# Hybrid layer: gated retention and linear recurrence, normalised and projected

A Trainium2 kernel in Tile, and a series of changes to it. Each change is traced through the code, then its result is given.

The first phase multiplies the gain-scaled, transposed input by the columns of `w_in` with a seven-product block scheme (`P1` to `P7`), each fp32 operand split into an fp32r high and low part and each 128-row step of a product run as three matmuls. `Runner` walks 20 `Quad` objects, and short closures in `fillers` (convolution, gates, scan, rotation) are popped between the products. Intermediate results go to DRAM tiles: `l_d` holds the recurrence output, `qk_d`, `v_d` and `g_d` feed the retention, and `o_d` receives its two halves from `flip`. The output projection runs two passes over `l_d` and two over `o_d`, while the retention pieces are popped from `fillers` twice per `unit_o` in the first three passes. Dependencies tracked on every tile, in the order in which the code issues the accesses, and a fixed number of slots per tag order everything.

## The inputs

The reference program's inputs, by name, type and shape:

~~~text
x: float32 [1, 1024, 1024]
norm_in_g: float32 [1024]
w_in: float32 [1024, 6144]
conv_w: float32 [4, 1024]
conv_b: float32 [1024]
gate_a_w: float32 [8, 128, 128]
gate_a_b: float32 [8, 128]
gate_x_w: float32 [8, 128, 128]
gate_x_b: float32 [8, 128]
lru_lambda: float32 [1024]
w_out: float32 [2048, 1024]
norm_out_g: float32 [1024]
~~~

## The kernel

This version passes the check below.

~~~python
import math
from contextlib import ExitStack
import numpy as np
import concourse.bass as bass
import concourse.tile as tile
from concourse import mybir
from concourse._compat import with_exitstack
F32 = mybir.dt.float32
F32R = mybir.dt.float32r
I32 = mybir.dt.int32
AF = mybir.ActivationFunctionType
ALU = mybir.AluOpType
P = 128
T = 1024
D = 1024
NT = T // P
NK = D // P
H = 8
HD = 128
EPS = 1e-6
CONV = 4
LRU_C = 8.0
C_Q, C_K, C_V, C_G, C_XL, C_GL = (i * 1024 for i in range(6))
RSQRT_MAGIC = 1597463007.0
PAR_GIN, PAR_CW, PAR_CB, PAR_BA, PAR_BX, PAR_LAM = 0, 8, 40, 48, 56, 64
PAR_N = 72
def decay_logs():
    h = np.arange(H, dtype=np.float32)
    return np.log1p(-np.exp2(-5.0 - h)).astype(np.float64)
@with_exitstack
def hybrid_layer(
    ctx: ExitStack,
    tc: tile.TileContext,
    x: bass.AP,
    xT: bass.AP,
    par: bass.AP,
    w_in: bass.AP,
    gate_w: bass.AP,
    w_out: bass.AP,
    g_out: bass.AP,
    cst: bass.AP,
    ident_in: bass.AP,
    mask_in: bass.AP,
    rot_t: bass.AP,
    rot_n: bass.AP,
    out: bass.AP,
):
    nc = tc.nc
    pe, act, dve, pool, sp = nc.tensor, nc.scalar, nc.vector, nc.gpsimd, nc.sync
    log_g = decay_logs()
    gamma_c = [float(np.float32(math.exp(P * log_g[h]))) for h in range(H)]
    HALF = D // 2
    TH = T // 2
    DRAM = bass.MemoryType.DRAM
    def pool_on(side, name, bufs):
        return tc.tile_pool(name=name, bufs=bufs, side=side, reuse_waits="tile")
    const = ctx.enter_context(tc.tile_pool(name="const", bufs=1, side="left"))
    small = ctx.enter_context(tc.tile_pool(name="small", bufs=4, side="left"))
    ps_p = ctx.enter_context(tc.tile_pool(name="ps_p", bufs=8, space=bass.MemoryType.PSUM))
    dram = ctx.enter_context(tc.tile_pool(name="dram", bufs=1, space=DRAM))
    def psum():
        return ps_p.tile([P, 512], F32, name="pp", tag="pp")
    def rsqrt(v, n):
        i = small.tile([P, n], I32, name="rs_i", tag=f"rs_i{n}")
        y = small.tile([P, n], F32, name="rs_y", tag=f"rs_y{n}")
        s = small.tile([P, n], F32, name="rs_s", tag=f"rs_s{n}")
        dve.tensor_scalar(out=i, in0=v.bitcast(I32), scalar1=1, scalar2=None,
                          op0=ALU.logical_shift_right)
        dve.tensor_scalar(out=y.bitcast(I32), in0=i, scalar1=-1.0, scalar2=RSQRT_MAGIC,
                          op0=ALU.mult, op1=ALU.add)
        for _ in range(3):
            dve.scalar_tensor_tensor(out=s, in0=y, scalar=-0.5, in1=v, op0=ALU.mult, op1=ALU.mult)
            dve.tensor_tensor(out=s, in0=s, in1=y, op=ALU.mult)
            dve.scalar_tensor_tensor(out=y, in0=s, scalar=1.5, in1=y, op0=ALU.add, op1=ALU.mult)
        return y
    def rsqrt_act(v, n):
        y = small.tile([P, n], F32, name="rs_y", tag=f"rs_y{n}")
        s = small.tile([P, n], F32, name="rs_s", tag=f"rs_s{n}")
        act.activation(out=s, in_=v, func=AF.Sqrt)
        dve.reciprocal(out=y, in_=s)
        dve.scalar_tensor_tensor(out=s, in0=y, scalar=-0.5, in1=v, op0=ALU.mult, op1=ALU.mult)
        dve.tensor_tensor(out=s, in0=s, in1=y, op=ALU.mult)
        dve.scalar_tensor_tensor(out=y, in0=s, scalar=1.5, in1=y, op0=ALU.add, op1=ALU.mult)
        return y
    def split(src, hi, lo):
        act.copy(out=hi, in_=src)
        dve.tensor_tensor(out=lo, in0=src, in1=hi.bitcast(F32), op=ALU.subtract)
    def mm3(ps, lhs, rhs, first, last):
        (lh, ll), (rh, rl) = lhs, rhs
        for j, (a, b) in enumerate(((lh, rh), (lh, rl), (ll, rh))):
            pe.matmul(ps, a, b, start=first and j == 0, stop=last and j == 2,
                      skip_group_check=True)
    NAMES = ("P1", "P2", "P6", "P5", "P7", "P4", "P3")
    class Parts:
        def __init__(self, pool, tag="w"):
            self.hi, self.lo = [[pool.tile([P, 2, 512], F32R, name=tag + n, tag=tag)
                                 for _ in range(2)] for n in "hl"]
        def put(self, i, src):
            split(src, self.hi[i], self.lo[i])
        def put_row(self, k, src):
            split(src, *self.row(k))
        def row(self, k):
            return self.hi[k // 2][:, k % 2], self.lo[k // 2][:, k % 2]
        def token(self, k, t):
            return tuple(a[:, t * P:(t + 1) * P] for a in self.row(k))
    par_sb = const.tile([P, PAR_N], F32, name="par_sb")
    sp.dma_start(out=par_sb, in_=par)
    ss = const.tile([P, NT], F32, name="ss")
    ms = const.tile([P, NT], F32, name="ms")
    rstd = const.tile([P, NT], F32, name="rstd")
    rstd_b = const.tile([P, T], F32, name="rstd_b")
    cst_sb = const.tile([P, 2 * H], F32, name="cst_sb")
    ident = const.tile([P, P], F32, name="ident")
    v_d = dram.tile([2, NT, P, 512], F32, name="v_d")
    qk_d = dram.tile([2, NT, P, 2, 4, P], F32, name="qk_d")
    g_d = dram.tile([2, NT, P, 4, P], F32, name="g_d")
    o_d = dram.tile([NT, P, 2, 4, P], F32, name="o_d")
    l_d = dram.tile([8, P, T], F32, name="l_d")
    s_stack = ExitStack()
    xs_pool = {n: s_stack.enter_context(pool_on("right", "s" + n, 4)) for n in NAMES}
    slabs = s_stack.enter_context(pool_on("right", "slabs", 9))
    raw = s_stack.enter_context(pool_on("right", "raw", 2))
    sums = s_stack.enter_context(pool_on("right", "sums", 2))
    xs, xr = {}, {}
    def load_x(name, pl, tag, kh, th, each=None):
        xr[name] = []
        for i in range(2):
            a = pl.tile([P, 2, 512], F32, name="x" + name, tag=tag)
            for j in range(2):
                k = kh * 4 + i * 2 + j
                sp.dma_start(out=a[:, j], in_=xT[k * P:(k + 1) * P, th * TH:(th + 1) * TH])
                gain = par_sb[:, PAR_GIN + k:PAR_GIN + k + 1]
                if each:
                    dve.tensor_scalar(out=a[:, j], in0=a[:, j], scalar1=gain, scalar2=None,
                                      op0=ALU.mult)
                    each(2 * i + j, a[:, j])
                else:
                    act.activation(out=a[:, j], in_=a[:, j], func=AF.Copy, scale=gain)
            xr[name].append(a)
    def combine(out, a, b, op):
        for o, x_, y_ in zip(out, a, b):
            dve.tensor_tensor(out=o, in0=x_, in1=y_, op=op)
    def x_parts(name, src):
        xs[name] = Parts(xs_pool[name])
        for i in range(2):
            xs[name].put(i, src[i])
    def token_rms(pl, tag):
        for t in range(NT):
            def f(t=t):
                xt = pl.tile([P, T], F32, name="xt", tag=tag)
                sp.dma_start(out=xt, in_=x[t * P:(t + 1) * P, :])
                act.activation(out=xt, in_=xt, func=AF.Square, accum_out=ss[:, t:t + 1])
            yield f
        def g():
            dve.tensor_scalar(out=ms, in0=ss, scalar1=1.0 / D, scalar2=EPS, op0=ALU.mult, op1=ALU.add)
            for js in (slice(0, 4), slice(4, 8)):
                dve.tensor_copy(out=rstd[:, js], in_=rsqrt(ms[:, js], 4))
        yield g
    def make_rstd_b():
        ones = sums.tile([P, P], F32, name="ones", tag="sum")
        dve.memset(ones, 1.0)
        for th in range(2):
            diag = raw.tile([P, 4, P], F32, name="diag", tag="raw")
            dve.tensor_tensor(out=diag, in0=ident.unsqueeze(1).to_broadcast([P, 4, P]),
                              in1=rstd[:, 4 * th:4 * th + 4].unsqueeze(2).to_broadcast([P, 4, P]),
                              op=ALU.mult)
            ps = psum()
            pe.matmul(ps, ones, diag.rearrange("p a b -> p (a b)"), start=True, stop=True)
            act.copy(out=rstd_b[:, th * 512:(th + 1) * 512], in_=ps)
    lam = par_sb[:, PAR_LAM:PAR_LAM + 8]
    c1 = const.tile([P, 8], F32, name="c1")
    c2 = const.tile([P, 8], F32, name="c2")
    def decay_exponent():
        sp_a = const.tile([P, 8], F32, name="sp_a")
        sp_b = const.tile([P, 8], F32, name="sp_b")
        sp_c = const.tile([P, 8], F32, name="sp_c")
        act.activation(out=sp_a, in_=lam, func=AF.Abs)
        act.activation(out=sp_a, in_=sp_a, func=AF.Exp, scale=-1.0)
        dve.tensor_scalar(out=sp_b, in0=sp_a, scalar1=2.0, scalar2=None, op0=ALU.add)
        dve.reciprocal(out=sp_b, in_=sp_b)
        dve.tensor_tensor(out=sp_a, in0=sp_a, in1=sp_b, op=ALU.mult)
        dve.tensor_tensor(out=sp_b, in0=sp_a, in1=sp_a, op=ALU.mult)
        dve.tensor_scalar(out=sp_c, in0=sp_b, scalar1=2.0 / 17.0, scalar2=None, op0=ALU.mult)
        for j in range(15, 1, -2):
            dve.scalar_tensor_tensor(out=sp_c, in0=sp_c, scalar=2.0 / j, in1=sp_b,
                                     op0=ALU.add, op1=ALU.mult)
        dve.scalar_tensor_tensor(out=sp_c, in0=sp_c, scalar=2.0, in1=sp_a, op0=ALU.add, op1=ALU.mult)
        dve.tensor_scalar(out=sp_b, in0=lam, scalar1=-1.0, scalar2=0.0, op0=ALU.mult, op1=ALU.max)
        dve.tensor_tensor(out=sp_b, in0=sp_b, in1=sp_c, op=ALU.add)
        dve.tensor_scalar(out=c1, in0=sp_b, scalar1=-LRU_C, scalar2=None, op0=ALU.mult)
        dve.tensor_scalar(out=c2, in0=sp_b, scalar1=-2.0 * LRU_C, scalar2=None, op0=ALU.mult)
    def v_phase():
        with pool_on("left", "vb", 6) as vb, pool_on("left", "vo", 10) as vo:
            bw, c, todo = {}, {}, []
            def half():
                return vo.tile([P, 512], F32, name="vo", tag="vo")
            def load(kh, ch, pl, tag, each=None):
                r = []
                for i in range(2):
                    a = pl.tile([P, 2, 512], F32, name="bt", tag=tag)
                    r0 = kh * HALF + i * 256
                    for j in range(2):
                        sp.dma_start(out=a[:, j], in_=w_in[r0 + j * P:r0 + (j + 1) * P,
                                                           C_V + ch * HALF:C_V + (ch + 1) * HALF])
                    r.append(a)
                return r
            def w_parts(name, src):
                bw[name] = Parts(slabs)
                for i in range(2):
                    bw[name].put(i, src[i])
            def product(name, ps, t, first, last, ks=range(4)):
                for k in ks:
                    mm3(ps, xs[name].token(k, t), bw[name].row(k), first and k == 0, last and k == 3)
            def fill():
                f = todo.pop(0) if todo else None
                if f:
                    f()
            def snap(n, t, ps):
                c[n, t] = half()
                act.copy(out=c[n, t], in_=ps)
            def put(n, t, ps, op, hf, th):
                a = c.pop((n, t))
                dve.tensor_tensor(out=a, in0=ps, in1=a, op=op)
                sp.dma_start(out=v_d[hf, 4 * th + t], in_=a)
            A = [psum() for _ in range(4)]
            xs["P1"], bw["P1"] = Parts(xs_pool["P1"]), Parts(slabs)
            xr["A11"] = [xs_pool["P3"].tile([P, 2, 512], F32, name="xA11", tag="w") for _ in range(2)]
            b11 = [vb.tile([P, 2, 512], F32, name="bt", tag="bt") for _ in range(2)]
            for k in range(4):
                xa, ba = xr["A11"][k // 2][:, k % 2], b11[k // 2][:, k % 2]
                sp.dma_start(out=xa, in_=xT[k * P:(k + 1) * P, :TH])
                sp.dma_start(out=ba, in_=w_in[k * P:(k + 1) * P, C_V:C_V + HALF])
                dve.tensor_scalar(out=xa, in0=xa, scalar1=par_sb[:, PAR_GIN + k:PAR_GIN + k + 1],
                                  scalar2=None, op0=ALU.mult)
                bw["P1"].put_row(k, ba)
                xs["P1"].put_row(k, xa)
            for k in range(4):
                for t in range(4):
                    product("P1", A[t], t, True, False, [k])
            b21 = load(1, 0, vb, "bt")
            load_x("A12", xs_pool["P4"], "w", 1, 0)
            w_parts("P2", b21)
            x_parts("P2", xr["A12"])
            for t in range(4):
                snap("c11", t, A[t])
            load_x("A21", xs_pool["P4"], "w", 0, 1)
            b12 = load(0, 1, vb, "bt")
            load_x("A22", sums, "sum", 1, 1)
            b22 = load(1, 1, raw, "raw")
            combine(b11, b11, b12, ALU.add)
            w_parts("P5", b11)
            s1 = [xs_pool["P3"].tile([P, 2, 512], F32, name="xS1", tag="w") for _ in range(2)]
            combine(s1, xr["A21"], xr["A22"], ALU.subtract)
            x_parts("P5", s1)
            for t in range(4):
                ps = psum()
                product("P2", ps, t, True, True)
                put("c11", t, ps, ALU.add, 0, 0)
                fill()
            E = [psum() for _ in range(4)]
            for t in range(4):
                product("P5", E[t], t, True, False)
                fill()
            combine(b11, b11, b22, ALU.add)
            w_parts("P6", b11)
            s3 = xr["A21"]
            combine(s3, xr["A11"], s3, ALU.subtract)
            s2 = xr["A11"]
            combine(s2, s1, s2, ALU.subtract)
            x_parts("P6", s2)
            sp.dma_start(out=cst_sb, in_=cst)
            sp.dma_start(out=ident, in_=ident_in)
            todo.extend(token_rms(vb, "bt"))
            for t in range(4):
                product("P6", A[t], t, False, False)
                snap("c12", t, A[t])
                fill()
            combine(b12, b12, b22, ALU.add)
            w_parts("P7", b12)
            x_parts("P7", s3)
            for t in range(4):
                product("P7", A[t], t, False, False)
                snap("c22", t, A[t])
                put("c22", t, E[t], ALU.subtract, 1, 1)
                fill()
            w_parts("P3", b22)
            s4 = xr["A12"]
            combine(s4, s2, s4, ALU.add)
            x_parts("P3", s4)
            b21 = load(1, 0, vb, "bt")
            combine(b11, b11, b21, ALU.add)
            w_parts("P4", b11)
            x_parts("P4", xr["A22"])
            todo.append(make_rstd_b)
            for t in range(4):
                product("P3", E[t], t, False, True)
                put("c12", t, E[t], ALU.subtract, 1, 0)
                fill()
            for t in range(4):
                product("P4", A[t], t, False, True)
                a = half()
                act.copy(out=a, in_=A[t])
                sp.dma_start(out=v_d[0, 4 + t], in_=a)
                fill()
            while todo:
                fill()
            decay_exponent()
    v_phase()
    class Quad:
        def __init__(self, col, pool_c, tag, post, halves=False):
            self.col, self.pool_c, self.tag, self.post = col, pool_c, tag, post
            self.order = "p (kh k) (h j c) -> p kh k j h c" if halves else \
                "p (kh k) (j h c) -> p kh k j h c"
        def load(self):
            r = raw.tile([P, 8, 256], F32, name="wraw", tag="raw")
            for kh in range(2):
                sp.dma_start(out=r[:, 4 * kh:4 * kh + 4],
                             in_=w_in[kh * HALF:(kh + 1) * HALF, self.col:self.col + 256]
                             .rearrange("(k p) c -> p k c", p=P))
            b = r.rearrange(self.order, kh=2, j=2, h=2)
            self.b = [[b[:, kh, :, j] for j in range(2)] for kh in range(2)]
            self.w = {}
        def pair(self):
            return [slabs.tile([P, 2, 4, 2, 64], F32R, name="wq", tag="w") for _ in range(2)]
        def put(self, name, h, l):
            h, l = [a.rearrange("p k h c -> p k (h c)") for a in (h, l)]
            self.w[name] = lambda k: (h[:, k], l[:, k])
        def prep1(self):
            (b11, b12), (b21, b22) = self.b
            s = slabs.tile([P, 2, 4, 2, 64], F32R, name="w11", tag="w")
            split(b11, s[:, 0], s[:, 1])
            self.put("P1", s[:, 0], s[:, 1])
            self.t24 = sums.tile([P, 2, 4, 2, 64], F32, name="t24", tag="sum")
            self.t13 = sums.tile([P, 2, 4, 2, 64], F32, name="t13", tag="sum")
            dve.tensor_tensor(out=self.t13[:, 0], in0=b11, in1=b12, op=ALU.add)
            dve.tensor_tensor(out=self.t24[:, 0], in0=self.t13[:, 0], in1=b22, op=ALU.add)
        def prep2(self):
            (b11, b12), (b21, b22) = self.b
            h, l = self.pair()
            for j, b in enumerate((b21, b22)):
                act.copy(out=h[:, j], in_=b)
            for j, (b, n) in enumerate(((b21, "P2"), (b22, "P3"))):
                dve.tensor_tensor(out=l[:, j], in0=b, in1=h[:, j].bitcast(F32), op=ALU.subtract)
                self.put(n, h[:, j], l[:, j])
            dve.tensor_tensor(out=self.t24[:, 1], in0=self.t24[:, 0], in1=b21, op=ALU.add)
        def prep3(self):
            (b11, b12), (b21, b22) = self.b
            h, l = self.pair()
            split(self.t24, h, l)
            self.put("P6", h[:, 0], l[:, 0])
            self.put("P4", h[:, 1], l[:, 1])
            dve.tensor_tensor(out=self.t13[:, 1], in0=b12, in1=b22, op=ALU.add)
        def prep4(self):
            h, l = self.pair()
            split(self.t13, h, l)
            self.put("P5", h[:, 0], l[:, 0])
            self.put("P7", h[:, 1], l[:, 1])
        def mm(self, name, ps, first, last):
            for k in range(4):
                mm3(ps, self.w[name](k), xs[name].row(k), first and k == 0, last and k == 3)
        def p1(self):
            self.cx, self.cy = [self.pool_c.tile([P, T], F32, name="c" + n, tag=self.tag)
                                for n in "xy"]
            self.A = psum()
            self.mm("P1", self.A, True, False)
            act.copy(out=self.cx[:, :TH], in_=self.A)
        def p2(self):
            ps = psum()
            self.mm("P2", ps, True, True)
            c = self.cx[:, :TH]
            dve.tensor_tensor(out=c, in0=ps, in1=c, op=ALU.add)
        def p6(self):
            self.mm("P6", self.A, False, False)
            act.copy(out=self.cy[:, :TH], in_=self.A)
        def p5(self):
            self.E = psum()
            self.mm("P5", self.E, True, False)
        def p7(self):
            self.mm("P7", self.A, False, False)
            c = self.cy[:, TH:]
            act.copy(out=c, in_=self.A)
            dve.tensor_tensor(out=c, in0=self.E, in1=c, op=ALU.subtract)
        def p4(self):
            self.mm("P4", self.A, False, True)
            act.copy(out=self.cx[:, TH:], in_=self.A)
        def p3(self):
            self.mm("P3", self.E, False, True)
            c = self.cy[:, :TH]
            dve.tensor_tensor(out=c, in0=self.E, in1=c, op=ALU.subtract)
    fillers = []
    def fill():
        if fillers:
            f = fillers.pop(0)
            if f:
                f()
    class Runner:
        def __init__(self, quads):
            self.q, self.i = quads, 0
            quads[0].load()
            for f in (quads[0].prep1, quads[0].prep2, quads[0].prep3, quads[0].prep4):
                f()
            quads[0].p1()
        def step(self):
            q = self.q[self.i]
            n = self.q[self.i + 1] if self.i + 1 < len(self.q) else None
            if n:
                n.load()
            q.p2()
            fill()
            q.p6()
            if n:
                n.prep1()
            fill()
            q.p5()
            fill()
            q.p7()
            if n:
                n.prep2()
            fill()
            if n:
                n.p1()
                n.prep3()
                fill()
            q.p4()
            fill()
            q.p3()
            if n:
                n.prep4()
            fill()
            q.post(q)
            self.i += 1
    def col(base, b):
        return par_sb[:, base + b:base + b + 1]
    ph_stack = ExitStack()
    gwp = ctx.enter_context(pool_on("left", "gwp", 1))
    w4 = ph_stack.enter_context(pool_on("left", "w4", 10))
    def big(dt=F32, name="big"):
        return w4.tile([P, T], dt, name=name, tag="w4")
    def post_gr(p):
        def gate(h, c):
            dve.tensor_tensor(out=c, in0=c, in1=rstd_b, op=ALU.mult)
            act.activation(out=c, in_=c, func=AF.Silu)
            sp.dma_start(out=g_d[h // 4, :, :, h % 4].rearrange("n p c -> p n c"),
                         in_=c.rearrange("p (n c) -> p n c", n=NT))
        def post(q):
            for i, c in enumerate((q.cx, q.cy)):
                fillers.append(lambda i=i, c=c: gate(2 * p + i, c))
        return post
    lru = {}
    def lru_conv(b, c):
        cw = [col(PAR_CW + 3 * b + j, b) for j in range(CONV)]
        def tap(d):
            dve.scalar_tensor_tensor(out=xc[:, d:], in0=c[:, :T - d], scalar=cw[3 - d],
                                     in1=xc[:, d:], op0=ALU.mult, op1=ALU.add)
        def first():
            nonlocal xc
            dve.tensor_tensor(out=c, in0=c, in1=rstd_b, op=ALU.mult)
            xc = big(name="xc")
            act.activation(out=xc, in_=c, func=AF.Identity, scale=cw[3], bias=col(PAR_CB, b))
            tap(1)
        def rest():
            tap(2)
            tap(3)
        def parts():
            xh, xl = big(F32R, "xh"), big(F32R, "xlo")
            split(xc, xh, xl)
            lru[b] = xc, xh, xl
        xc = None
        return [first, rest, parts]
    def lru_gates(gw, b):
        xc, xh, xl = lru[b]
        r, y = big(name="r"), big(name="y")
        o = (b % 2) * 256
        for dst, w, bias in ((r, o, PAR_BA), (y, o + P, PAR_BX)):
            for th in range(2):
                s = slice(th * 512, (th + 1) * 512)
                ps = psum()
                mm3(ps, tuple(gw[:, i, w:w + P] for i in range(2)), (xh[:, s], xl[:, s]), True, True)
                act.activation(out=dst[:, s], in_=ps, func=AF.Sigmoid, bias=col(bias, b))
        dve.tensor_tensor(out=y, in0=y, in1=xc, op=ALU.mult)
        lru[b] = r, y
    def lru_decay(bs):
        for b in bs:
            r, y = lru[b]
            a = big(name="a")
            act.activation(out=a, in_=r, func=AF.Exp, scale=c1[:, b:b + 1])
            act.activation(out=r, in_=r, func=AF.Exp, scale=c2[:, b:b + 1])
            act.activation(out=r, in_=r, func=AF.Relu, scale=-1.0, bias=1.0)
            lru[b] = r, y, a
    def lru_root(bs):
        for b in bs:
            act.activation(out=lru[b][0], in_=lru[b][0], func=AF.Sqrt)
    def lru_scan(b):
        r, y, a = lru[b]
        dve.tensor_tensor(out=y, in0=y, in1=r, op=ALU.mult)
        dve.tensor_tensor_scan(out=y, data0=a, data1=y, initial=0.0, op0=ALU.mult, op1=ALU.add)
    def lru_gated(b, g):
        y = lru.pop(b)[1]
        dve.tensor_tensor(out=y, in0=y, in1=g[b], op=ALU.mult)
        sp.dma_start(out=l_d[b], in_=y)
    def lru_quads():
        quads = []
        for p in range(4):
            bs = (2 * p, 2 * p + 1)
            g, gw = {}, []
            def gate_w_parts(p=p, gw=gw):
                gr = sums.tile([P, 2, 512], F32, name="graw", tag="sum")
                sp.dma_start(out=gr[:, 0], in_=gate_w[:, 512 * p:512 * p + 512])
                gw.append(gwp.tile([P, 2, 512], F32R, name="gw", tag="gw"))
                split(gr[:, 0], gw[0][:, 0], gw[0][:, 1])
            def post_x(q, bs=bs, gw=gw, gate_w_parts=gate_w_parts):
                x0, x1 = lru_conv(bs[0], q.cx), lru_conv(bs[1], q.cy)
                fillers.extend(x0 + [
                    gate_w_parts, x1[0], lambda: lru_gates(gw[0], bs[0]), *x1[1:], None, None,
                    lambda: lru_gates(gw[0], bs[1]), lambda: lru_decay(bs), lambda: lru_root(bs), lambda: lru_scan(bs[0]),
                    lambda: lru_scan(bs[1])])
            def post_g(q, bs=bs, g=g):
                def gate(b, c):
                    dve.tensor_tensor(out=c, in0=c, in1=rstd_b, op=ALU.mult)
                    act.activation(out=c, in_=c, func=AF.Silu)
                    g[b] = c
                for b, c in zip(bs, (q.cx, q.cy)):
                    fillers.extend([lambda b=b, c=c: gate(b, c), lambda b=b: lru_gated(b, g)])
            quads.append(Quad(C_XL + 256 * p, w4, "w4", post_x))
            quads.append(Quad(C_GL + 256 * p, w4, "w4", post_g))
            quads.append(Quad(C_G + 256 * p, w4, "w4", post_gr(p)))
        return quads
    rot = []
    def load_rot():
        for j in range(2):
            r = big(name="rot")
            sp.dma_start(out=r, in_=rot_t[:, j])
            dve.tensor_tensor(out=r, in0=r, in1=rstd_b, op=ALU.mult)
            rot.append(r)
    def post_qk(p, j):
        def turn(cx, cy):
            if not rot:
                load_rot()
            cos, sin = rot
            t = [big(name="t") for _ in range(2)]
            dve.tensor_tensor(out=t[0], in0=cy, in1=sin, op=ALU.mult)
            dve.tensor_tensor(out=t[1], in0=cx, in1=sin, op=ALU.mult)
            return t
        def post(q):
            t, cs = [], (q.cx, q.cy)
            def rest(d):
                c = cs[d]
                dve.tensor_tensor(out=c, in0=c, in1=rot[0], op=ALU.mult)
                dve.tensor_tensor(out=c, in0=c, in1=t[d], op=(ALU.subtract, ALU.add)[d])
                for i in range(2):
                    h = 2 * p + i
                    sp.dma_start(out=qk_d[h // 4, :, 64 * d:64 * d + 64, j, h % 4]
                                 .rearrange("n p c -> p n c"),
                                 in_=c[64 * i:64 * i + 64].rearrange("p (n c) -> p n c", n=NT))
            fillers.extend([lambda: t.extend(turn(*cs)), lambda: rest(0), lambda: rest(1)])
        return post
    def qk_quads():
        return [Quad((C_Q, C_K)[j] + 256 * p, w4, "w4", post_qk(p, j), halves=True)
                for p in range(4) for j in range(2)]
    lq = lru_quads()
    run = Runner(lq + qk_quads())
    while run.i < len(run.q):
        run.step()
    early = raw.tile([P, 2, 2, 512], F32, name="early", tag="raw")
    for j in range(2):
        row = D + (4 + 2 * j) * P
        sp.dma_start(out=early[:, j], in_=w_out[row:row + 256, 0:512].rearrange("(k p) c -> p k c", p=P))
    s_stack.close()
    op = {n: ctx.enter_context(pool_on("right", n, k)) for n, k in (
        ("wraw", 3), ("y0", 2), ("wo", 10), ("qkc", 4), ("yl", 14), ("vc", 4), ("h", 8))}
    def slab(row, col, r=None):
        if r is None:
            r = op["wraw"].tile([P, 2, 512], F32, name="wor", tag="wor")
            sp.dma_start(out=r, in_=w_out[row:row + 256, col:col + 512]
                         .rearrange("(k p) c -> p k c", p=P))
        hi, lo = [op["wo"].tile([P, 2, 512], F32R, name="wo", tag="wo") for _ in range(2)]
        split(r, hi, lo)
        return [(hi[:, j], lo[:, j]) for j in range(2)]
    def group(row0, col, ks=range(0, NK, 2)):
        return [a for k in ks for a in slab(row0 + k * P, col)]
    last_load = [None]
    def y_tile(src, t):
        pl = "yl" if t else "y0"
        r = op["wraw"].tile([P, NK, P], F32, name="yraw", tag="wor")
        last_load[0] = sp.dma_start(out=r, in_=src)
        hi, lo = [op[pl].tile([P, NK, P], F32R, name="yt", tag=pl) for _ in range(2)]
        split(r, hi, lo)
        return hi, lo
    hres = []
    for t in range(NT):
        r = op["h"].tile([P, T], F32, name="h", tag="h")
        hres.append(r)
    def unit_o(ps, y, wg, cols, fills=True):
        for k in range(NK):
            mm3(ps, tuple(a[:, k] for a in y), tuple(a[:, cols] for a in wg[k]), k == 0, k == NK - 1)
            if fills and k in (3, 7):
                fill()
    yl = {}
    def load_yl(t):
        yl[t] = y_tile(l_d[:, :, t * P:(t + 1) * P].rearrange("k p c -> p k c"), t)
    def load_yr(t):
        yl[t] = y_tile(o_d[t].rearrange("p f h c -> p (f h) c"), t)
    load_yl(0)
    w_o = group(D, 0, (0, 2))
    for j in range(2):
        w_o += slab(None, None, early[:, j])
    load_yl(1)
    act.activation(out=small.tile([P, 1], F32, name="root", tag="root"), in_=rstd[:, 0:1],
                   func=AF.Sqrt)
    while fillers:
        fill()
    ph_stack.close()
    ph_next = {}
    ret = ctx.enter_context(ExitStack())
    mask_sb = gwp.tile([P, H, P], F32, name="mask", tag="gw")
    sp.dma_start(out=mask_sb, in_=mask_in)
    for name, n in (("kn", 2), ("sm", 2), ("gch", 3), ("st", 4),
                    ("yn", 2), ("ot", 2)):
        ph_next[name] = ret.enter_context(pool_on("left", name, n))
    ph_next["qkc"], ph_next["vc"] = op["qkc"], op["vc"]
    fin = ctx.enter_context(pool_on("left", "fin", 1))
    junkp = ctx.enter_context(pool_on("left", "junk", 2))
    def heads(f):
        for h in range(4):
            f(h, slice(h * P, (h + 1) * P))
    class Retention:
        def __init__(self, hf):
            self.hf = hf
            self.mask = mask_sb[:, 4 * hf:4 * hf + 4]
            self.st = None
            self.sm, self.qk, self.v, self.kn, self.g = {}, {}, {}, {}, {}
        def load(self, n):
            self.qk[n] = ph_next["qkc"].tile([P, 2, 512], F32, name="qkc", tag="qkc")
            sp.dma_start(out=self.qk[n],
                         in_=qk_d[self.hf, n].rearrange("p j h c -> p j (h c)"))
            self.v[n] = ph_next["vc"].tile([P, 512], F32, name="vc", tag="vc")
            sp.dma_start(out=self.v[n], in_=v_d[self.hf, n])
            act.activation(out=self.v[n], in_=self.v[n], func=AF.Copy, scale=rstd[:, n:n + 1])
            self.g[n] = ph_next["gch"].tile([P, 512], F32, name="gch", tag="gch")
            sp.dma_start(out=self.g[n], in_=g_d[self.hf, n].rearrange("p h c -> p (h c)"))
        def scores(self, n):
            if n == 0:
                self.load(0)
            if n + 1 < NT:
                self.load(n + 1)
            q, k = self.qk[n][:, 0], self.qk[n][:, 1]
            psc = psum()
            heads(lambda h, hs: pe.matmul(psc[:, hs], k[:, hs], q[:, hs], start=True, stop=True))
            sm = ph_next["sm"].tile([P, 4, P], F32, name="sm", tag="sm")
            dve.tensor_tensor(out=sm, in0=psc.rearrange("p (h q) -> p h q", h=4), in1=self.mask,
                              op=ALU.mult)
            self.sm[n] = sm
            if n + 1 < NT:
                pk = psum()
                heads(lambda h, hs: pe.transpose(pk[:, hs], k[:, hs], ident))
                kn = ph_next["kn"].tile([P, 512], F32, name="kn", tag="kn")
                z = 4 * self.hf
                heads(lambda h, hs: act.activation(out=kn[:, hs], in_=pk[:, hs], func=AF.Copy,
                                                   scale=cst_sb[:, z + h:z + h + 1]))
                self.kn[n] = kn
        def state(self, n):
            self.st_next = None
            if n + 1 == NT:
                return
            pkv = psum()
            kn, vn = self.kn.pop(n), self.v[n]
            heads(lambda h, hs: pe.matmul(pkv[:, hs], kn[:, hs], vn[:, hs], start=True, stop=True))
            new = ph_next["st"].tile([P, 4, P], F32, name="st", tag="st")
            if self.st is None:
                act.copy(out=new.rearrange("p h e -> p (h e)"), in_=pkv)
            else:
                heads(lambda h, hs: dve.scalar_tensor_tensor(
                    out=new[:, h], in0=self.st[:, h], scalar=gamma_c[4 * self.hf + h],
                    in1=pkv[:, hs], op0=ALU.mult, op1=ALU.add))
            self.st_next = new
        def out(self, n):
            hf, q, vn, sm, st = self.hf, self.qk.pop(n)[:, 0], self.v.pop(n), self.sm.pop(n), self.st
            po = psum()
            for h in range(4):
                hs = slice(h * P, (h + 1) * P)
                if st is not None:
                    pe.matmul(po[:, hs], q[:, hs], st[:, h], start=True, stop=False)
                pe.matmul(po[:, hs], sm[:, h], vn[:, hs], start=st is None, stop=True)
            stats = small.tile([P, 4, 6], F32, name="stats", tag="stats")
            mv = small.tile([P, 4, 2], F32, name="mv", tag="mv")
            heads(lambda h, hs: dve.bn_stats(out=stats[:, h], in_=po[:, hs]))
            heads(lambda h, hs: dve.bn_aggr(out=mv[:, h], in_=stats[:, h]))
            ve = small.tile([P, 4], F32, name="ve", tag="ve")
            dve.tensor_tensor(out=ve, in0=mv[:, :, 1], in1=cst_sb[:, H + 4 * hf:H + 4 * hf + 4],
                              op=ALU.add)
            rs = rsqrt_act(ve, 4)
            yn = ph_next["yn"].tile([P, 512], F32, name="yn", tag="yn")
            nb = small.tile([P, 4], F32, name="nb", tag="nb")
            dve.scalar_tensor_tensor(out=nb, in0=mv[:, :, 0], scalar=-1.0, in1=rs, op0=ALU.mult,
                                     op1=ALU.mult)
            heads(lambda h, hs: act.activation(out=yn[:, hs], in_=po[:, hs], func=AF.Identity,
                                               scale=rs[:, h:h + 1], bias=nb[:, h:h + 1]))
            self.yn = yn
            self.st = self.st_next
        def flip(self, n):
            py, yn = psum(), self.yn
            heads(lambda h, hs: pe.transpose(py[:, hs], yn[:, hs], ident))
            ot = ph_next["ot"].tile([P, 512], F32, name="ot", tag="ot")
            dve.tensor_tensor(out=ot, in0=py, in1=self.g.pop(n), op=ALU.mult)
            sp.dma_start(out=o_d[n, :, self.hf].rearrange("p h c -> p (h c)"), in_=ot)
    def pieces(a, b):
        def first(r, n):
            if n < NT:
                r.scores(n)
            if n:
                r.flip(n - 1)
        f = []
        for n in range(NT + 1):
            m = n - 1
            f.append(lambda n=n: first(a, n))
            if m >= 0:
                f.append(lambda m=m: first(b, m))
            if n < NT:
                f.append(lambda n=n: (a.state(n), a.out(n)))
            if m >= 0:
                f.append(lambda m=m: (b.state(m), b.out(m)))
        return f + [None, lambda: first(b, NT)]
    p_a, p_b, *rest = pieces(Retention(0), Retention(1))
    rest[0], rest[1] = rest[1], rest[0]
    fillers.extend([None, None, p_a, None, p_b] + rest)
    for dh in range(2):
        cols = slice(dh * HALF, (dh + 1) * HALF)
        w_cur = w_o
        nxt = (D, HALF) if dh == 0 else (0, 0)
        if dh == 1:
            w_o = group(*nxt, (0,))
        for t in range(NT):
            if dh == 0 and 0 < t < NT - 1:
                load_yl(t + 1)
            if dh == 0 and t == 2:
                w_o = group(*nxt, (0,))
            ps = psum()
            unit_o(ps, yl[t], w_cur, slice(0, HALF))
            r = hres[t][:, cols]
            with tc.issue_after(last_load[0].ins):
                sp.dma_start(out=r, in_=x[t * P:(t + 1) * P, cols])
            dve.tensor_tensor(out=r, in0=ps, in1=r, op=ALU.add)
            if dh == 1 and 0 < t < NT - 2:
                load_yr(t - 1)
            if t == NT - 2:
                w_o += group(*nxt, (2, 4, 6))
    gain2 = fin.tile([P, T], F32, name="gain2")
    sp.dma_start(out=gain2, in_=g_out.partition_broadcast(P))
    dve.tensor_tensor(out=gain2, in0=gain2, in1=gain2, op=ALU.add)
    ssum = const.tile([P, NT, 2], F32, name="ssum")
    def square(dst, src):
        junk = junkp.tile([P, 512], F32, name="junk", tag="junk")
        act.activation(out=junk[:, :src.shape[-1]], in_=src, func=AF.Square, accum_out=dst)
    w_cur, w_o = w_o, group(0, HALF, (0,))
    for t in range(NT):
        if t == 4:
            while fillers:
                fill()
        if t in (0, 2, 4):
            load_yr(t // 2 + 5)
        elif t == NT - 2:
            w_o += group(0, HALF, (2, 4, 6))
        ps = psum()
        unit_o(ps, yl[t], w_cur, slice(0, HALF))
        r = hres[t][:, :HALF]
        m = ssum[:, t, 0:1]
        dve.tensor_tensor(out=r, in0=ps, in1=r, op=ALU.add)
        square(m, r)
        dve.tensor_scalar(out=m, in0=m, scalar1=1.0 / D, scalar2=EPS, op0=ALU.mult, op1=ALU.add)
        dve.tensor_tensor(out=r, in0=r, in1=gain2[:, :HALF], op=ALU.mult)
    for t in range(NT):
        r = hres[t][:, HALF:]
        mean, part = ssum[:, t, 0:1], ssum[:, t, 1:2]
        cuts = [0, HALF] if t < NT - 1 else [0, HALF // 2, HALF]
        for c0, c1_ in zip(cuts, cuts[1:]):
            ps = psum()
            unit_o(ps[:, :c1_ - c0], yl[t], w_o, slice(c0, c1_), False)
            dve.tensor_tensor(out=r[:, c0:c1_], in0=ps[:, :c1_ - c0], in1=r[:, c0:c1_], op=ALU.add)
            square(part, r[:, c0:c1_])
            if c1_ < HALF:
                dve.scalar_tensor_tensor(out=mean, in0=part, scalar=1.0 / D, in1=mean,
                                         op0=ALU.mult, op1=ALU.add)
                part = small.tile([P, 1], F32, name="part", tag="part")
        v = small.tile([P, 1], F32, name="v", tag="v")
        root = small.tile([P, 1], F32, name="root", tag="root")
        half = small.tile([P, 1], F32, name="half", tag="half")
        act.activation(out=root, in_=part, func=AF.Sqrt, scale=1.0 / D, bias=mean)
        dve.scalar_tensor_tensor(out=v, in0=part, scalar=1.0 / D, in1=mean,
                                 op0=ALU.mult, op1=ALU.add)
        dve.reciprocal(out=half, in_=root)
        dve.scalar_tensor_tensor(out=v, in0=v, scalar=half, in1=root, op0=ALU.mult, op1=ALU.add)
        dve.reciprocal(out=half, in_=v)
        rows = slice(t * P, (t + 1) * P)
        act.activation(out=hres[t][:, :HALF], in_=hres[t][:, :HALF], func=AF.Copy, scale=half)
        sp.dma_start(out=out[rows, :HALF], in_=hres[t][:, :HALF])
        dve.scalar_tensor_tensor(out=r, in0=r, scalar=half, in1=gain2[:, HALF:],
                                 op0=ALU.mult, op1=ALU.mult)
        sp.dma_start(out=out[rows, HALF:], in_=r)
def shape_constants():
    f32 = np.float32
    inv_freq = f32(10000.0) ** (-np.arange(0, HD, 2, dtype=f32) / f32(HD))
    ang = np.arange(T, dtype=f32)[:, None] * inv_freq[None, :]
    cos, sin = np.cos(ang).astype(f32), np.sin(ang).astype(f32)
    rot_t = np.empty((P, 2, T), f32)
    rot_t[:64, 0] = rot_t[64:, 0] = cos.T
    rot_t[:64, 1] = rot_t[64:, 1] = sin.T
    rot_n = np.stack([cos, sin], axis=1).reshape(NT, P, 2, 64).transpose(1, 0, 2, 3)
    lg = decay_logs()
    i = np.arange(P, dtype=np.float64)
    cst = np.empty((P, 2 * H), f32)
    cst[:, :H] = np.exp((P - 1 - i)[:, None] * lg) * HD ** -0.5
    cst[:, H:] = EPS * np.exp(-2.0 * (i + 1)[:, None] * lg)
    causal = (i[:, None] <= i[None, :]).astype(np.float64)
    mask = (causal[:, None, :] * (np.exp(-(i + 1)[:, None] * lg) * HD ** -0.5)[:, :, None]).astype(f32)
    return {
        "cst": cst, "ident_in": np.eye(P, dtype=f32), "mask_in": mask, "rot_t": rot_t,
        "rot_n": np.ascontiguousarray(rot_n),
    }
_ORDER = ["x", "xT", "par", "w_in", "gate_w", "w_out", "g_out",
          "cst", "ident_in", "mask_in", "rot_t", "rot_n"]
def kernel(x, norm_in_g, w_in, conv_w, conv_b, gate_a_w, gate_a_b, gate_x_w, gate_x_b,
           lru_lambda, w_out, norm_out_g):
    import concourse.bacc as bacc
    from concourse.bass_utils import run_bass_kernel_spmd
    def arr(a):
        return np.asarray(a)
    x2 = arr(x).reshape(T, D)
    par = np.concatenate([
        arr(norm_in_g).reshape(8, P).T,
        arr(conv_w).reshape(CONV, 8, P).transpose(2, 1, 0).reshape(P, 32),
        arr(conv_b).reshape(8, P).T,
        arr(gate_a_b).T,
        arr(gate_x_b).T,
        arr(lru_lambda).reshape(8, P).T,
    ], axis=1)
    arrays = {
        "x": x2,
        "xT": x2.T,
        "par": par,
        "w_in": arr(w_in),
        "gate_w": np.stack([arr(gate_a_w), arr(gate_x_w)], axis=2).transpose(1, 0, 2, 3).reshape(P, -1),
        "w_out": arr(w_out),
        "g_out": arr(norm_out_g),
        **shape_constants(),
    }
    arrays = {f"in_{k}": np.ascontiguousarray(v) for k, v in arrays.items()}
    nc = bacc.Bacc("TRN2", target_bir_lowering=False, num_devices=1, dynamic_dma_scratch_size=1024)
    args = []
    for name in _ORDER:
        a = arrays[f"in_{name}"]
        args.append(nc.dram_tensor(f"in_{name}", a.shape, mybir.dt.from_np(a.dtype),
                                   kind="ExternalInput").ap())
    args.append(nc.dram_tensor("out_0", (T, D), F32, kind="ExternalOutput").ap())
    with tile.TileContext(nc) as tc:
        hybrid_layer(tc, *args)
    r = run_bass_kernel_spmd(nc, [arrays], core_ids=[0])
    return r.results[0]["out_0"].reshape(1, T, D)
~~~

## The check

Each version is built for the chip and then run in the instruction-level simulator with its race detector on. The run must end, and the outputs must be finite and agree with the reference within bounds. A version can fail by a data race (a PSUM bank conflict among them), a semaphore race, a deadlock, NaN or inf, wrong values, a read of memory that it has not written, or a refusal by the build. The simulator fills memory that was never written with NaN and refuses most reads of bytes that still belong to an earlier tile. Tile gives a tile its slot at its first write; tiles of one tag take their slots in the order in which the code first writes them, while other ready work may be reordered; a deadlock over slots is found when the kernel is built.

## Change 1, to the kernel above

~~~diff
--- before.py
+++ after.py
@@ -561,29 +561,23 @@
     run = Runner(lq + qk_quads())
     while run.i < len(run.q):
         run.step()
-    early = raw.tile([P, 2, 2, 512], F32, name="early", tag="raw")
-    for j in range(2):
-        row = D + (4 + 2 * j) * P
-        sp.dma_start(out=early[:, j], in_=w_out[row:row + 256, 0:512].rearrange("(k p) c -> p k c", p=P))
     s_stack.close()
     op = {n: ctx.enter_context(pool_on("right", n, k)) for n, k in (
-        ("wraw", 3), ("y0", 2), ("wo", 10), ("qkc", 4), ("yl", 14), ("vc", 4), ("h", 8))}
-    def slab(row, col, r=None):
-        if r is None:
-            r = op["wraw"].tile([P, 2, 512], F32, name="wor", tag="wor")
-            sp.dma_start(out=r, in_=w_out[row:row + 256, col:col + 512]
-                         .rearrange("(k p) c -> p k c", p=P))
+        ("qkc", 4), ("wraw", 3), ("wo", 10), ("yl", 16), ("vc", 4), ("h", 8))}
+    def slab(row, col):
+        r = op["wraw"].tile([P, 2, 512], F32, name="wor", tag="wor")
+        sp.dma_start(out=r, in_=w_out[row:row + 256, col:col + 512]
+                     .rearrange("(k p) c -> p k c", p=P))
         hi, lo = [op["wo"].tile([P, 2, 512], F32R, name="wo", tag="wo") for _ in range(2)]
         split(r, hi, lo)
         return [(hi[:, j], lo[:, j]) for j in range(2)]
     def group(row0, col, ks=range(0, NK, 2)):
         return [a for k in ks for a in slab(row0 + k * P, col)]
     last_load = [None]
-    def y_tile(src, t):
-        pl = "yl" if t else "y0"
+    def y_tile(src):
         r = op["wraw"].tile([P, NK, P], F32, name="yraw", tag="wor")
         last_load[0] = sp.dma_start(out=r, in_=src)
-        hi, lo = [op[pl].tile([P, NK, P], F32R, name="yt", tag=pl) for _ in range(2)]
+        hi, lo = [op["yl"].tile([P, NK, P], F32R, name="yt", tag="yt") for _ in range(2)]
         split(r, hi, lo)
         return hi, lo
     hres = []
@@ -595,18 +589,13 @@
             mm3(ps, tuple(a[:, k] for a in y), tuple(a[:, cols] for a in wg[k]), k == 0, k == NK - 1)
             if fills and k in (3, 7):
                 fill()
+    w_o = group(D, 0)
     yl = {}
     def load_yl(t):
-        yl[t] = y_tile(l_d[:, :, t * P:(t + 1) * P].rearrange("k p c -> p k c"), t)
+        yl[t] = y_tile(l_d[:, :, t * P:(t + 1) * P].rearrange("k p c -> p k c"))
     def load_yr(t):
-        yl[t] = y_tile(o_d[t].rearrange("p f h c -> p (f h) c"), t)
+        yl[t] = y_tile(o_d[t].rearrange("p f h c -> p (f h) c"))
     load_yl(0)
-    w_o = group(D, 0, (0, 2))
-    for j in range(2):
-        w_o += slab(None, None, early[:, j])
-    load_yl(1)
-    act.activation(out=small.tile([P, 1], F32, name="root", tag="root"), in_=rstd[:, 0:1],
-                   func=AF.Sqrt)
     while fillers:
         fill()
     ph_stack.close()
@@ -720,20 +709,15 @@
             if m >= 0:
                 f.append(lambda m=m: (b.state(m), b.out(m)))
         return f + [None, lambda: first(b, NT)]
-    p_a, p_b, *rest = pieces(Retention(0), Retention(1))
-    rest[0], rest[1] = rest[1], rest[0]
-    fillers.extend([None, None, p_a, None, p_b] + rest)
+    fillers.extend(pieces(Retention(0), Retention(1)))
     for dh in range(2):
         cols = slice(dh * HALF, (dh + 1) * HALF)
         w_cur = w_o
         nxt = (D, HALF) if dh == 0 else (0, 0)
-        if dh == 1:
-            w_o = group(*nxt, (0,))
+        w_o = group(*nxt, (0,))
         for t in range(NT):
-            if dh == 0 and 0 < t < NT - 1:
+            if dh == 0 and t + 1 < NT:
                 load_yl(t + 1)
-            if dh == 0 and t == 2:
-                w_o = group(*nxt, (0,))
             ps = psum()
             unit_o(ps, yl[t], w_cur, slice(0, HALF))
             r = hres[t][:, cols]
~~~

The change drops `early`, folds `y0` into a 16-slot `yl`, reorders the right-side pools and the loads before the loop, and queues the retention pieces unpadded and in natural order. Two things are to be checked: whether the `wo`, `wraw` and `yl` slots requested in the new order can all be granted, and whether both halves of `o_d[t]` are stored before each `load_yr(t)` reads them.

`group(D, 0)` writes eight `wo` tiles and `w_o = group(*nxt, (0,))` two more, which makes ten. The three slabs requested at `t == NT - 2` need six slots of `w_cur`, whose last readers are token 7's matmuls. Those matmuls use none of the new tiles. The slabs' raw copies meanwhile hold the three `wraw` slots, and token 7 requests none. `load_yl(0)` to `load_yl(7)` fill the sixteen `yl` slots, and `load_yr(t - 1)` takes the pair last read at token `t - 1`. Every request is granted. In the natural piece order a `gch` load can wait for a `flip` coded after it, but that `flip` and the `out` before it read only tiles loaded earlier.

The earlier drain leaves `fillers` empty, and `pieces` supplies 35 entries. Half 0 of `o_d[m]` is stored by entry 4m+3, half 1 by entry 4m+8, or 35 for m = 7. Each `unit_o` pops two. In pass `dh == 1`, `load_yr(t - 1)` follows 2t+18 pops and needs 4t+4: 28 against 24 at `t` = 5. `load_yr(5)` follows 32 and needs 28. `load_yr(6)` follows 36 calls, past the end, and `load_yr(7)` follows the drain. Each store is issued first, so the dependency on `o_d` orders its load.

Verdict: it passes the check.

Result: the version passed the check.

## Change 2, on top of change 1

~~~diff
--- before.py
+++ after.py
@@ -320,6 +320,23 @@
             b = r.rearrange(self.order, kh=2, j=2, h=2)
             self.b = [[b[:, kh, :, j] for j in range(2)] for kh in range(2)]
             self.w = {}
+            self.t13 = sums.tile([P, 2, 4, 2, 64], F32, name="t13", tag="sum")
+            for j, (kh0, kh1) in enumerate(((0, 0), (0, 1))):
+                for kh, jj, o in ((kh0, j, None), (kh1, 1, ALU.add)):
+                    src = w_in[kh * HALF:(kh + 1) * HALF, self.col:self.col + 256] \
+                        .rearrange(self.order.replace("p (kh k)", "(k p)").replace("kh ", ""), p=P, j=2, h=2)[:, :, jj]
+                    if self.order.endswith("(h j c) -> p kh k j h c"):
+                        for h in range(2):
+                            if o is None:
+                                sp.dma_start(out=self.t13[:, j, :, h], in_=src[:, :, h])
+                            else:
+                                for k in (0, 2):
+                                    pool.dma_start(out=self.t13[:, j, k:k + 2, h], in_=src[:, k:k + 2, h], accum_op=o)
+                    elif o is None:
+                        sp.dma_start(out=self.t13[:, j].rearrange("p k h c -> p k (h c)"), in_=src.rearrange("p k h c -> p k (h c)"))
+                    else:
+                        for k in (0, 2):
+                            pool.dma_start(out=self.t13[:, j, k:k + 2].rearrange("p k h c -> p k (h c)"), in_=src[:, k:k + 2].rearrange("p k h c -> p k (h c)"), accum_op=o)
         def pair(self):
             return [slabs.tile([P, 2, 4, 2, 64], F32R, name="wq", tag="w") for _ in range(2)]
         def put(self, name, h, l):
@@ -331,8 +348,6 @@
             split(b11, s[:, 0], s[:, 1])
             self.put("P1", s[:, 0], s[:, 1])
             self.t24 = sums.tile([P, 2, 4, 2, 64], F32, name="t24", tag="sum")
-            self.t13 = sums.tile([P, 2, 4, 2, 64], F32, name="t13", tag="sum")
-            dve.tensor_tensor(out=self.t13[:, 0], in0=b11, in1=b12, op=ALU.add)
             dve.tensor_tensor(out=self.t24[:, 0], in0=self.t13[:, 0], in1=b22, op=ALU.add)
         def prep2(self):
             (b11, b12), (b21, b22) = self.b
@@ -737,11 +752,12 @@
         act.activation(out=junk[:, :src.shape[-1]], in_=src, func=AF.Square, accum_out=dst)
     w_cur, w_o = w_o, group(0, HALF, (0,))
     for t in range(NT):
-        if t == 4:
+        if t < 2:
+            load_yr(t + 5)
+        elif t == 3:
             while fillers:
                 fill()
-        if t in (0, 2, 4):
-            load_yr(t // 2 + 5)
+            load_yr(NT - 1)
         elif t == NT - 2:
             w_o += group(0, HALF, (2, 4, 6))
         ps = psum()
~~~

The change also forms `t13` in `Quad.load` by plain and accumulating DMAs from `w_in`, and moves the last `load_yr` calls earlier. Two things are to be checked: whether `t13`, `t24` and `graw` can share the two `sums` slots now that `t13` is first written in `load`, and whether the `flip` stores to `o_d[6]` and `o_d[7]` precede the `load_yr` calls that read them.

For each quad the tag `sum` is first written by the plain DMA into `t13` in `load`, then by `t24` in `prep1`. A step makes seven fills, so three steps use up the 15, 4 and 2 entries of `post_x`, `post_g` and `post_gr`. `fillers` is therefore empty at each `post_x`, and `gate_w_parts`, its fourth entry, runs after `prep2` of the next step. There `graw` waits for `t24`, whose last reader is `split(self.t24, h, l)` in `prep3`. That split needs slab slots freed by `p7`, coded earlier, and nothing from `graw`. `prep4` then frees `t13`, and the split into `gw` frees `graw`, both coded before the next `load`. Two slots suffice. For `j` = 0 the plain DMA writes `b11` and the accumulating ones add `b12`; both access the tracked tile `t13`, so the add into `t24[:, 0]` in `prep1` waits for their sum, and `prep3` still overwrites `t13[:, 1]`.

The starting version queues 35 unpadded pieces. The second half of `o_d[6]` is stored by the 32nd and that of `o_d[7]` by the 35th; the first halves are the 27th and 31st. Two passes pop 32 and token 0 of the third pops two, so `load_yr(t + 5)` at `t` = 1 follows 34. The list is already empty at the drain at `t == 3`, before `load_yr(NT - 1)`. Both loads are issued after their stores.

Verdict: it passes the check.

Result: the version passed the check.

## Change 3, on top of change 2

~~~diff
--- before.py
+++ after.py
@@ -364,7 +364,6 @@
             split(self.t24, h, l)
             self.put("P6", h[:, 0], l[:, 0])
             self.put("P4", h[:, 1], l[:, 1])
-            dve.tensor_tensor(out=self.t13[:, 1], in0=b12, in1=b22, op=ALU.add)
         def prep4(self):
             h, l = self.pair()
             split(self.t13, h, l)
~~~

The change deletes from `prep3` the vector add that wrote `b12` plus `b22` into `self.t13[:, 1]`. Two things are to be checked: whether the DMAs in `Quad.load` leave exactly that sum in `t13[:, 1]` for both column orders, and whether the `split` of `t13` in `prep4` is ordered after the last accumulating DMA into it.

For `j` = 1 the loop in `load` has `kh0, kh1` = 0, 1. The plain DMA takes `kh` = 0, `jj` = 1, which is `b12`; the accumulating one takes `kh` = 1, `jj` = 1, which is `b22`. The source view uses the same `self.order` with rows as `(k p)`, so it cuts `w_in` exactly as `self.b` cuts `r`. With `(h j c)` columns both values of `h` are visited; otherwise `h c` is moved as one run. The slices `k:k + 2` for 0 and 2 cover all four `k`. Every element of `t13[:, 1]` gets one plain write and one addition: `b12` plus `b22`.

The plain DMAs leave on `sp` and the accumulating ones on `pool`. The Trainium skill's DMA page allows accumulation from GpSimd and says that only the full completion count orders two DMAs. Both kinds access the tracked tile `t13`, so each accumulation waits for the plain write to its bytes. `split(self.t13, h, l)` in `prep4` is coded later and reads the whole tile, so its copy and subtract wait for every accumulation. The deleted add only rewrote the same sum.

Verdict: it passes the check.

Result: the version passed the check.

## Change 4, to the kernel above

~~~diff
--- before.py
+++ after.py
@@ -753,11 +753,12 @@
         act.activation(out=junk[:, :src.shape[-1]], in_=src, func=AF.Square, accum_out=dst)
     w_cur, w_o = w_o, group(0, HALF, (0,))
     for t in range(NT):
-        if t == 4:
+        if t < 2:
+            load_yr(t + 5)
+        elif t == 3:
             while fillers:
                 fill()
-        if t in (0, 2, 4):
-            load_yr(t // 2 + 5)
+            load_yr(NT - 1)
         elif t == NT - 2:
             w_o += group(0, HALF, (2, 4, 6))
         ps = psum()
~~~

The change issues `load_yr(5)` and `load_yr(6)` at the first two tokens of the third output pass, and drains `fillers` and issues `load_yr(7)` at `t == 3`. Two things are to be checked: whether the `fill` calls made before `load_yr(6)` have popped both `flip(6)` pieces that write `o_d[6]`, and whether the `yl` slots for these loads are free by their new positions.

`pieces` returns 35 entries, and `fillers.extend([None, None, p_a, None, p_b] + rest)` pads them to 38, so from the fifth piece on each sits three places later. `flip(6)` of the first half is in the 27th piece, popped 30th. `flip(6)` of the second half is in `first(b, 7)`, the 32nd piece, popped 35th. Each `unit_o` pops two: 16 per `dh` pass, 32 before the third pass, and 34 after its token 0. `load_yr(6)` now stands at the top of `t` = 1, with 34 pops made.

The `yl` slots are no obstacle: the pairs of `load_yl(5)` to `load_yl(7)` are last read in pass `dh == 1`.

The 35th pop happens inside token 1's `unit_o`, after the load. The store into `o_d[6, :, 1]` is therefore issued behind the read, and the tracked dependency makes that store wait for the load instead of the reverse. `load_yr(6)` fetches one written half and one half of DRAM that nothing has filled, which is NaN here.

Verdict: it produces NaN or inf.

Result: the version produced NaN or inf.

~~~text
NonfiniteError: o_d_77 has 65536 nan elements, 50%
~~~

## Change 5, to the kernel above

~~~diff
--- before.py
+++ after.py
@@ -727,13 +727,10 @@
         cols = slice(dh * HALF, (dh + 1) * HALF)
         w_cur = w_o
         nxt = (D, HALF) if dh == 0 else (0, 0)
-        if dh == 1:
-            w_o = group(*nxt, (0,))
+        w_o = group(*nxt, (0,))
         for t in range(NT):
-            if dh == 0 and 0 < t < NT - 1:
+            if dh == 0 and t + 1 < NT:
                 load_yl(t + 1)
-            if dh == 0 and t == 2:
-                w_o = group(*nxt, (0,))
             ps = psum()
             unit_o(ps, yl[t], w_cur, slice(0, HALF))
             r = hres[t][:, cols]
~~~

The change prefetches the next pass's first weight slab at the start of both `dh` passes and calls `load_yl(t + 1)` from `t == 0`, so `load_yl(1)` runs twice. Two things are to be checked: whether the 14 `yl` slots can serve the repeated `load_yl(1)` along with the other tokens, and whether the ten `wo` slots can hold the current group and the slab prefetched at the pass's start.

`yl` holds 14 slots, seven pairs; token 0 lives in `y0`. The early `load_yl(1)` writes one pair, the one at `t` = 0 a second, and `load_yl(2)` to `load_yl(6)` five more, which fills all seven. `load_yl(7)` at `t` = 6 needs an eighth pair. Rebinding `yl[1]` leaves the first pair with no matmul reader, so its accesses end with the copy and subtract of its own `split`. It is released long before, and `load_yl(7)` takes it. In pass `dh == 1`, `load_yr(1)` is requested at `t` = 2, after token 1 last read the second pair, and later loads follow the same rule.

The first group occupies eight `wo` tiles: four from `group(D, 0, (0, 2))` and four from `early`. The slab at the pass's start adds two, exactly ten. At `t == NT - 2` six more tiles are requested; they wait for `w_cur`, whose final readers are token 7's matmuls. These depend on `yl[7]` and `w_cur`, never on the waiting slabs, so the slots come free. Pass `dh == 1` again holds eight plus two.

Verdict: it passes the check.

Result: the version passed the check.

## Change 6, on top of change 2

~~~diff
--- before.py
+++ after.py
@@ -348,6 +348,8 @@
             split(b11, s[:, 0], s[:, 1])
             self.put("P1", s[:, 0], s[:, 1])
             self.t24 = sums.tile([P, 2, 4, 2, 64], F32, name="t24", tag="sum")
+            self.t13 = sums.tile([P, 2, 4, 2, 64], F32, name="t13", tag="sum")
+            dve.tensor_tensor(out=self.t13[:, 0], in0=b11, in1=b12, op=ALU.add)
             dve.tensor_tensor(out=self.t24[:, 0], in0=self.t13[:, 0], in1=b22, op=ALU.add)
         def prep2(self):
             (b11, b12), (b21, b22) = self.b
~~~

The change makes `prep1` allocate a new `self.t13` and fill its first half with a vector add, after `load` has already built a `t13` by DMA. Two things are to be checked: whether the two `sums` slots can serve the `t13` of `load`, the `t13` of `prep1` and `t24`, and whether both halves of the new `t13` are written before `prep4` splits it.

Within one quad the tag `sum` is first written by the DMAs of `load`, next by `dve.tensor_tensor(out=self.t13[:, 0], in0=b11, in1=b12, op=ALU.add)`, then by the add into `t24[:, 0]`. `self.t13` is rebound before anything reads the tile built in `load`, so that tile's accesses end with its last accumulating DMA. It holds one slot, the new `t13` takes the other, and `t24` takes the first once those DMAs have completed. None of them waits on `prep1`. The next request, `graw` or the following `load`, waits for `t24` after the split in `prep3` or for `t13` after the one in `prep4`. Both splits are coded before the following `load`; the one in `prep3` is coded after `graw` but needs nothing from it, so two slots serve all three tiles.

The vector add in `prep1` fills `self.t13[:, 0]` of the new tile. `prep3` in the version it starts from still has `dve.tensor_tensor(out=self.t13[:, 1], in0=b12, in1=b22, op=ALU.add)`, and `self.t13` there is the rebound tile. Both adds are coded before `split(self.t13, h, l)` in `prep4`, whose reads wait for them. The split sees two written halves with the intended sums.

Verdict: it passes the check.

Result: the version passed the check.
